# Hybrid attention stream: chunk mask by a full-height matmul, one semaphore per bias-table reload, explicit nops after waits, accumulation flags in the sample stick-breaking scores

A Trainium2 kernel in raw Bass, reviewed for correctness before it was run.

## The reference

~~~python
import math, functools
import jax, jax.numpy as jnp
from jax import lax
import numpy as np
D_MODEL = 1024
BATCH = 1
SEQ = 512
DEPTH = 2
DEC_BATCH = 1
DEC_SEQ = 32
PAST_LEN = 256
CHUNK = 64
Q_BLOCK = 128
EPS = 1e-6
H_A = 8
A_NOPE = 64
A_ROPE = 32
A_V = 64
Q_LORA = 384
KV_LORA = 256
ROPE_THETA = 10000.0
H_B = 8
D_B = 64
H_C = 8
D_C = 64
H_IDX = 8
D_IDX = 64
TOPK_MAX = 256
NUM_BUCKETS = 32
MAX_DISTANCE = 256
N_BRANCH = 3
MIX_W = 512
D_FF = 2816
IN_SPLITS = (Q_LORA, KV_LORA, A_ROPE,
             H_B * D_B, H_B * D_B, H_B * D_B,
             H_C * D_C, D_C, D_C, H_IDX * D_IDX, D_IDX, H_IDX,
             D_MODEL, D_MODEL, D_MODEL)
IN_OFFSETS = tuple(int(o) for o in np.cumsum(IN_SPLITS)[:-1])
N_IN = int(sum(IN_SPLITS))
kernel_name = 'hybrid_mla_stickbreak_dsa_stream'
def rmsnorm(x, g):
    xf = x.astype(jnp.float32)
    y = xf * lax.rsqrt(jnp.mean(xf * xf, axis=-1, keepdims=True) + EPS)
    return (y * g.astype(jnp.float32)).astype(x.dtype)
def rope(x, pos):
    half = x.shape[-1] // 2
    inv = ROPE_THETA ** (-jnp.arange(half, dtype=jnp.float32) / half)
    ang = pos.astype(jnp.float32)[:, None] * inv[None, :]
    ang = ang.reshape((1, ang.shape[0]) + (1,) * (x.ndim - 3) + (half,))
    c, s = jnp.cos(ang), jnp.sin(ang)
    xf = x.astype(jnp.float32)
    x1, x2 = xf[..., :half], xf[..., half:]
    return jnp.concatenate([x1 * c - x2 * s, x1 * s + x2 * c], axis=-1).astype(x.dtype)
def chunk_visible(q_pos, k_pos):
    return (k_pos // CHUNK) <= (q_pos // CHUNK)
def t5_bucket(rel):
    nb = NUM_BUCKETS // 2
    max_exact = nb // 2
    ret = jnp.where(rel > 0, nb, 0)
    n = jnp.abs(rel)
    nf = jnp.maximum(n, 1).astype(jnp.float32)
    large = max_exact + (jnp.log(nf / max_exact) / math.log(MAX_DISTANCE / max_exact)
                         * (nb - max_exact)).astype(jnp.int32)
    large = jnp.minimum(large, nb - 1)
    return ret + jnp.where(n < max_exact, n, large)
def sweep(attend, q_args, kv_args, q_pos, k_pos):
    t_q = q_pos.shape[0]
    if t_q <= Q_BLOCK:
        return attend(q_args, kv_args, q_pos, k_pos)
    past = k_pos.shape[0] - t_q
    outs = []
    for s in range(0, t_q, Q_BLOCK):
        e = min(s + Q_BLOCK, t_q)
        outs.append(attend(tuple(a[:, s:e] for a in q_args),
                           tuple(a[:, :past + e] for a in kv_args),
                           q_pos[s:e], k_pos[:past + e]))
    return jnp.concatenate(outs, axis=1)
def mla_attend(q_args, kv_args, q_pos, k_pos):
    q_nope, q_rope = q_args
    k_nope, k_rope, v = kv_args
    s = (jnp.einsum('bqhd,bkhd->bhqk', q_nope, k_nope)
         + jnp.einsum('bqhd,bkd->bhqk', q_rope, k_rope)).astype(jnp.float32)
    s = s * (A_NOPE + A_ROPE) ** -0.5
    s = jnp.where(chunk_visible(q_pos[:, None], k_pos[None, :]), s, -jnp.inf)
    p = jax.nn.softmax(s, axis=-1)
    return jnp.einsum('bhqk,bkhd->bqhd', p.astype(v.dtype), v)
def sb_attend(q_args, kv_args, q_pos, k_pos):
    (q,) = q_args
    k, v = kv_args
    z = jnp.einsum('bqhd,bkhd->bhqk', q, k).astype(jnp.float32) * D_B ** -0.5
    strict = k_pos[None, :] < q_pos[:, None]
    log_beta = jax.nn.log_sigmoid(z)
    log_keep = jnp.where(strict, jax.nn.log_sigmoid(-z), 0.0)
    log_stick = lax.cumsum(log_keep, axis=3, reverse=True) - log_keep
    a = jnp.where(strict, jnp.exp(log_beta + log_stick), 0.0)
    return jnp.einsum('bhqk,bkhd->bqhd', a, v.astype(jnp.float32)).astype(v.dtype)
def dsa_attend(topk, rel_bias, q_args, kv_args, q_pos, k_pos):
    q, qi, wi = q_args
    k, v, ki = kv_args
    vis = chunk_visible(q_pos[:, None], k_pos[None, :])
    rel = jax.nn.relu(jnp.einsum('bqhd,bkd->bqhk', qi, ki).astype(jnp.float32) * D_IDX ** -0.5)
    score = jnp.einsum('bqhk,bqh->bqk', rel, wi.astype(jnp.float32) * H_IDX ** -0.5)
    score = jnp.where(vis[None], score, -jnp.inf)
    kk = min(topk, k_pos.shape[0])
    _, sel = lax.top_k(score, kk)
    gather = jax.vmap(lambda a, i: a[i])
    k_sel = gather(k, sel)
    v_sel = gather(v, sel)
    pos_sel = k_pos[sel]
    valid = chunk_visible(q_pos[None, :, None], pos_sel)
    bias = rel_bias[t5_bucket(pos_sel - q_pos[None, :, None])]
    logits = (jnp.einsum('bqhd,bqjd->bhqj', q, k_sel).astype(jnp.float32) * D_C ** -0.5
              + jnp.moveaxis(bias.astype(jnp.float32), -1, 1))
    logits = jnp.where(valid[:, None], logits, -jnp.inf)
    p = jax.nn.softmax(logits, axis=-1)
    return jnp.einsum('bhqj,bqjd->bqhd', p.astype(v.dtype), v_sel)
def ffn_half(x, pre_g, w_up, w_down, post_g):
    h = rmsnorm(x, pre_g)
    gate, up = jnp.split(h @ w_up, 2, axis=-1)
    y = (jax.nn.silu(gate) * up) @ w_down
    return x + 0.5 * rmsnorm(y, post_g)
def mixer(x, l, past, P, rel_bias):
    b, t, _ = x.shape
    p_len = 0 if past is None else past[0].shape[1]
    q_pos = p_len + jnp.arange(t, dtype=jnp.int32)
    k_pos = jnp.arange(p_len + t, dtype=jnp.int32)
    u = rmsnorm(x, P['mix_pre_gain'][l])
    (q_lat, kv_lat, k_r, q_b, k_b, v_b, q_c, k_c, v_c, q_i, k_i, w_i,
     g_a, g_b, g_c) = jnp.split(u @ P['w_in'][l], IN_OFFSETS, axis=-1)
    c_q = rmsnorm(q_lat, P['mla_q_norm'][l])
    qa = (c_q @ P['w_mla_uq'][l]).reshape(b, t, H_A, A_NOPE + A_ROPE)
    qa_nope, qa_rope = qa[..., :A_NOPE], rope(qa[..., A_NOPE:], q_pos)
    c_kv = rmsnorm(kv_lat, P['mla_kv_norm'][l])
    k_rope = rope(k_r, q_pos)
    new_rows = (c_kv, k_rope,
                k_b.reshape(b, t, H_B, D_B), v_b.reshape(b, t, H_B, D_B),
                k_c, v_c, k_i)
    if past is None:
        full = new_rows
    else:
        full = tuple(jnp.concatenate([pa, nr], axis=1) for pa, nr in zip(past, new_rows))
    ckv_all, krope_all, kb_all, vb_all, kc_all, vc_all, ki_all = full
    kv = (ckv_all @ P['w_mla_ukv'][l]).reshape(b, -1, H_A, A_NOPE + A_V)
    o_a = sweep(mla_attend, (qa_nope, qa_rope),
                (kv[..., :A_NOPE], krope_all, kv[..., A_NOPE:]), q_pos, k_pos)
    o_b = sweep(sb_attend, (q_b.reshape(b, t, H_B, D_B),), (kb_all, vb_all), q_pos, k_pos)
    topk = min(TOPK_MAX, k_pos.shape[0] // 4)
    o_c = sweep(functools.partial(dsa_attend, topk, rel_bias),
                (q_c.reshape(b, t, H_C, D_C), q_i.reshape(b, t, H_IDX, D_IDX), w_i),
                (kc_all, vc_all, ki_all), q_pos, k_pos)
    w_br = P['w_branch'][l]
    merged = (jax.nn.sigmoid(g_a) * (o_a.reshape(b, t, MIX_W) @ w_br[0])
              + jax.nn.sigmoid(g_b) * (o_b.reshape(b, t, MIX_W) @ w_br[1])
              + jax.nn.sigmoid(g_c) * (o_c.reshape(b, t, MIX_W) @ w_br[2]))
    y = merged @ P['w_o'][l]
    return x + rmsnorm(y, P['mix_post_gain'][l]), new_rows
def trunk(x, past, P, rel_bias):
    rows = []
    for l in range(DEPTH):
        x = ffn_half(x, P['ffn_pre_gain'][l, 0], P['w_ffn_up'][l, 0],
                     P['w_ffn_down'][l, 0], P['ffn_post_gain'][l, 0])
        x, new = mixer(x, l, None if past is None else past[l], P, rel_bias)
        x = ffn_half(x, P['ffn_pre_gain'][l, 1], P['w_ffn_up'][l, 1],
                     P['w_ffn_down'][l, 1], P['ffn_post_gain'][l, 1])
        rows.append(new)
    return x, tuple(jnp.stack(group) for group in zip(*rows))
def setup_inputs(seed: int = 0) -> dict:
    key = jax.random.key(seed)
    ks = jax.random.split(key, 24)
    def nrm(k, shape, scale):
        return jax.random.normal(k, shape, jnp.float32) * scale
    def gain(k, shape):
        return 1.0 + 0.02 * jax.random.normal(k, shape, jnp.float32)
    return {
        'x_prompt': nrm(ks[0], (BATCH, SEQ, D_MODEL), 1.0),
        'x_sample': nrm(ks[1], (DEC_BATCH, DEC_SEQ, D_MODEL), 1.0),
        'cache_mla_ckv': nrm(ks[2], (DEPTH, DEC_BATCH, PAST_LEN, KV_LORA), 1.0),
        'cache_mla_krope': nrm(ks[3], (DEPTH, DEC_BATCH, PAST_LEN, A_ROPE), 1.0),
        'cache_sb_k': nrm(ks[4], (DEPTH, DEC_BATCH, PAST_LEN, H_B, D_B), 1.0),
        'cache_sb_v': nrm(ks[5], (DEPTH, DEC_BATCH, PAST_LEN, H_B, D_B), 1.0),
        'cache_dsa_k': nrm(ks[6], (DEPTH, DEC_BATCH, PAST_LEN, D_C), 1.0),
        'cache_dsa_v': nrm(ks[7], (DEPTH, DEC_BATCH, PAST_LEN, D_C), 1.0),
        'cache_dsa_kidx': nrm(ks[8], (DEPTH, DEC_BATCH, PAST_LEN, D_IDX), 1.0),
        'rel_bias': nrm(ks[9], (NUM_BUCKETS, H_C), 0.3),
        'ffn_pre_gain': gain(ks[10], (DEPTH, 2, D_MODEL)),
        'w_ffn_up': nrm(ks[11], (DEPTH, 2, D_MODEL, 2 * D_FF), D_MODEL ** -0.5),
        'w_ffn_down': nrm(ks[12], (DEPTH, 2, D_FF, D_MODEL), D_FF ** -0.5),
        'ffn_post_gain': gain(ks[13], (DEPTH, 2, D_MODEL)),
        'mix_pre_gain': gain(ks[14], (DEPTH, D_MODEL)),
        'w_in': nrm(ks[15], (DEPTH, D_MODEL, N_IN), D_MODEL ** -0.5),
        'mla_q_norm': gain(ks[16], (DEPTH, Q_LORA)),
        'w_mla_uq': nrm(ks[17], (DEPTH, Q_LORA, H_A * (A_NOPE + A_ROPE)), Q_LORA ** -0.5),
        'mla_kv_norm': gain(ks[18], (DEPTH, KV_LORA)),
        'w_mla_ukv': nrm(ks[19], (DEPTH, KV_LORA, H_A * (A_NOPE + A_V)), KV_LORA ** -0.5),
        'w_branch': nrm(ks[20], (DEPTH, N_BRANCH, MIX_W, D_MODEL), MIX_W ** -0.5),
        'w_o': nrm(ks[21], (DEPTH, D_MODEL, D_MODEL), D_MODEL ** -0.5),
        'mix_post_gain': gain(ks[22], (DEPTH, D_MODEL)),
    }
def reference(x_prompt, x_sample, cache_mla_ckv, cache_mla_krope, cache_sb_k, cache_sb_v,
              cache_dsa_k, cache_dsa_v, cache_dsa_kidx, rel_bias,
              ffn_pre_gain, w_ffn_up, w_ffn_down, ffn_post_gain,
              mix_pre_gain, w_in, mla_q_norm, w_mla_uq, mla_kv_norm, w_mla_ukv,
              w_branch, w_o, mix_post_gain):
    P = dict(ffn_pre_gain=ffn_pre_gain, w_ffn_up=w_ffn_up, w_ffn_down=w_ffn_down,
             ffn_post_gain=ffn_post_gain, mix_pre_gain=mix_pre_gain, w_in=w_in,
             mla_q_norm=mla_q_norm, w_mla_uq=w_mla_uq, mla_kv_norm=mla_kv_norm,
             w_mla_ukv=w_mla_ukv, w_branch=w_branch, w_o=w_o, mix_post_gain=mix_post_gain)
    y_prompt, (p_ckv, p_krope, p_sbk, p_sbv, p_dk, p_dv, p_dki) = trunk(x_prompt, None, P, rel_bias)
    caches = (cache_mla_ckv, cache_mla_krope, cache_sb_k, cache_sb_v,
              cache_dsa_k, cache_dsa_v, cache_dsa_kidx)
    past = [tuple(c[l] for c in caches) for l in range(DEPTH)]
    y_sample, (s_ckv, s_krope, s_sbk, s_sbv, s_dk, s_dv, s_dki) = trunk(x_sample, past, P, rel_bias)
    return (y_prompt, y_sample,
            p_ckv, p_krope, p_sbk, p_sbv, p_dk, p_dv, p_dki,
            s_ckv, s_krope, s_sbk, s_sbv, s_dk, s_dv, s_dki)
_drawn_inputs = setup_inputs
def setup_inputs(seed=0):
    import zlib
    import numpy as np
    out = dict(_drawn_inputs(seed))
    spreads = {}
    factors = {'mla_q_norm': 6.367, 'mla_kv_norm': 2.973}
    for name, (base, spread) in spreads.items():
        noise = np.random.default_rng([zlib.crc32(name.encode()), seed]).standard_normal(out[name].shape)
        drawn = base * np.exp(spread * noise) if base else spread * noise
        out[name] = __import__('jax').numpy.asarray(drawn.astype(out[name].dtype))
    for name, factor in factors.items():
        out[name] = (out[name] * factor).astype(out[name].dtype)
    return out
~~~

## The kernel before

This version failed with a data race:

~~~text
PsumBankConflict: PSUM bank conflict (core 0): PE WRITE(PS) and the earlier PE WRITE(PS) both use PSUM bank 1, partitions 0-31, and nothing orders them: the earlier instruction is PE instruction #1954 and engine PE is only synchronized with PE instructions through #1950. PSUM collision: two Tensor Engine matmuls from different row tiles (stationary operands at SBUF partitions 32 and 0, tiling mode 32x128) write the same PSUM bank quadrant (partitions 0-127 and 0-127) without ordering. The PE array runs different row tiles of one tiling mode concurrently; on trn2 this is NRT error 1004 (PSUM_COLLISION) at 4 or more fp32 columns per matmul and silently wrong sums at 1-2 columns. Order the two with a semaphore wait, or put them on different banks. (neuron-cc's scheduler fences such pairs, in a pass concourse does not run; Tile serializes the accesses to each PSUM bank.)
Prior Instruction I-3077 :  PE Matmult wait:S[probs_ready]>=R[PE_tmp_3074] out=[dt.float32@PS_set+512:[[4096, 128], [1, 128]]] in=[dt.float32@arena_set+1026088:[[31572, 32], [1, 128]], dt.float32@arena_set+1026888:[[31572, 32], [1, 128]]] start_tensor_calc=True stop_tensor_calc=False tile_size=(32, 128) tile_position=(32, 0) 
Current Instruction I-3079 :  PE Matmult out=[dt.float32@PS_set+512:[[4096, 128], [1, 128]]] in=[dt.float32@cst_set+768:[[896, 1], [1, 128]], dt.float32@cst_set+640:[[896, 1], [1, 128]]] start_tensor_calc=False stop_tensor_calc=True tile_size=(32, 128) tile_position=(0, 0)  update:S[s_done]++1
~~~

Parts that the change does not touch are left out, as marked.

~~~python
import math
from contextlib import ExitStack
import numpy as np
import concourse.bass as bass
from concourse import mybir
F32 = mybir.dt.float32
BF16 = mybir.dt.bfloat16
ALU = mybir.AluOpType
ACT = mybir.ActivationFunctionType
AX_X = mybir.AxisListType.X
P = 128
DEPTH, D, D_FF = 2, 1024, 2816
SEQ, NEW, PAST = 512, 32, 256
TOK = SEQ + NEW
HALF = TOK // 2
NKEY = SEQ + PAST + NEW
KEY_NEW = SEQ + PAST
CHUNK, QB = 64, 128
NBLK = SEQ // QB
H, DH, ROPE = 8, 64, 32
Q_LORA, KV_LORA = 384, 256
MIX = H * DH
KD, KF = D // P, D_FF // P
KQ, KKV = Q_LORA // P, KV_LORA // P
EPS = 1e-6
TOPK = min(256, SEQ // 4)
TOPK_S = min(256, (PAST + NEW) // 4)
BIG = 1.0e30
LOWEST = -3.0e38
SCALE_A = (64 + 32) ** -0.5
SCALE_C = DH ** -0.5
SCALE_I = DH ** -0.5 * H ** -0.5
NREL = 640
W_S = PAST + NEW
SLOT = 2048
NSLOT = 4
CH_FFN = KF + 2 * KD
CH_MIX = 48
CH_LAYER = 2 * CH_FFN + CH_MIX
assert CH_LAYER % NSLOT == 0
CH_A, CH_M, CH_B = 0, CH_FFN, CH_FFN + CH_MIX
T_FFN = (2 * KF + KD) // 2
T_MIX = 51
T_LAYER = 2 * T_FFN + T_MIX
T_A, T_M, T_B = 0, T_FFN, T_FFN + T_MIX
NORMS = {"pre_a": (0, 0, 8), "post_a": (1, 8, 8), "mix": (2, 16, 8), "q": (3, 24, 3), "kv": (4, 27, 2),
         "mix_post": (5, 29, 8), "pre_b": (6, 37, 8), "post_b": (7, 45, 8)}
N_NORM, N_SQ = 8, 53
UNITS = [(p, s, e) for p in range(4) for s in range(NBLK) for e in range(2)] + [(4, 4, 0), (4, 4, 1)]
N_UNIT = 2 * len(UNITS)
N_PAIR = 10
N_B = H * NBLK
MASK_AT = [0, 128, 384, 768, 1280]
MASK_W = [128, 256, 384, 512, W_S]
ACC_AT = {1: 0, 2: 256, 3: 640, 4: 1152}
def mixer_tiles():
    t = ["kI"] + [f"qI{i}" for i in range(4)] + ["kC"] + [f"v{i}" for i in range(5)]
    t += [f"qC{i}" for i in range(4)] + [f"qB{i}" for i in range(4)] + [f"kB{i}" for i in range(4)]
    t += ["kr", "krs"] + [f"ql{i}" for i in range(KQ)] + [f"kv{i}" for i in range(KKV)]
    t += [f"uq{i}" for i in range(4)] + ["qr0", "qs0", "qr1", "qs1"]
    t += [f"kA{i}" for i in range(4)] + [f"vA{i}" for i in range(4)]
    for n in range(KD):
        t += [f"g0_{n}", f"b0_{n}", f"g1_{n}", f"b1_{n}", f"g2_{n}", f"b2_{n}"]
    return t + [f"wo{n}" for n in range(KD)]
TILES = mixer_tiles()
assert len(TILES) == 2 * T_MIX
TILE = {name: i for i, name in enumerate(TILES)}
MIX_CHUNKS = ([("w_in", i, 2048, TILES[2 * i + 1]) for i in range(3)]
              + [("w_vb", 0, 2048, "v4"), ("w_vb", 1, 2048, "v4"), ("w_vc", 0, 576, "v4")]
              + [("w_in", 3 + i, 2048 if i < 9 else 1024, TILES[min(12 + 2 * i, 29)]) for i in range(10)]
              + [("w_uq", 0, 1536, "uq3"), ("w_uq", 1, 1536, "qs1"), ("w_ukn", 0, 1024, "kA3"), ("w_ukv", 0, 1024, "vA3")]
              + [("w_mg", 3 * n + b, 1536, f"b{b}_{n}") for n in range(KD) for b in range(3)]
              + [("w_out", i, 2048, f"wo{2 * i + 1}") for i in range(4)])
assert len(MIX_CHUNKS) == CH_MIX
def build(nc, d):
    with ExitStack() as ctx:
        def sb(name, shape, dt=F32):
            return ctx.enter_context(nc.sbuf_tensor(name, shape, dt))
        def sem(name):
            return ctx.enter_context(nc.semaphore(name))
        PS = ctx.enter_context(nc.psum_tensor("PS", [P, 8, 512], F32))
        xT = sb("xT", [P, KD, TOK])
        uT = sb("uT", [P, KD, SEQ + P])
        ring = sb("ring", [P, NSLOT, SLOT])
        cst = sb("cst", [P, 7, P])
        ropes = sb("ropes", [P, 2, TOK])
        gain = sb("gain", [P, DEPTH, N_SQ])
        g_now = sb("g_now", [P, N_SQ])
        sq = sb("sq", [P, 2, TOK])
        rstd = sb("rstd", [P, TOK])
        eps_c = sb("eps_c", [P, 1])
        m8 = sb("m8", [P, 8])
        cnt = sb("cnt", [P, 4])
        mx = sb("mx", [P, 2])
        nbias = sb("nbias", [P, 2])
        sums = sb("sums", [P, 2, 8])
        rinv = sb("rinv", [P, 2, 8])
        ARENA = 28472 + 3100
        arena = sb("arena", [P, ARENA])
        ones, neg_ones, neg_tri, ident, sb_mask = (cst[:, i, :] for i in range(5))
        row_lo, key_hi = cst[0:1, 5, :], cst[0:1, 6, :]
        def region(at, *shape):
            n = int(np.prod(shape))
            v = arena[:, at:at + n]
            if len(shape) == 2:
                v = v.rearrange("p (a b) -> p a b", a=shape[0])
            return v
        act_f = region(0, KF, TOK)
        y_f = region(KF * TOK, KD, TOK)
        qI = region(0, 4, SEQ + P)
        qAn = region(0, 4, TOK)
        kI = region(2560, NKEY)
        VB = region(3360, 7, 512)
        VC = region(6944, 7, DH)
        wI = region(7392, 5, H)
        kC = region(7432, NKEY)
        qC = region(8232, 4, TOK)
        qB = region(10408, 4, TOK)
        kB = region(12584, 4, NKEY)
        kr = region(15784, NKEY)
        qAr = region(16584, 2, TOK)
        kA = region(17672, 4, NKEY)
        VA = region(20872, 7, 512)
        msk = arena[:, 24456:24456 + 784].bitcast(BF16)
        WK = 25240
        ql = region(WK, KQ, TOK)
        ckv = region(WK + KQ * TOK, KKV, NKEY)
        XW = WK + KQ * TOK + KKV * NKEY
# ... lines 129 to 141 left out
        OT = region(WK + 2048, 2, 512)
        T5 = region(WK + 3072, 4, 512)
        T5s = region(WK + 5120, 2, W_S)
        assert WK + 6332 <= ARENA
        topw_tab = region(0, NREL)
        onehot = region(NREL, NREL)
        relb = region(2 * NREL, H)
        merged = region(17672, KD, TOK)
        y_m = region(3360, KD, TOK)
        sig = region(WK, 2, TOK)
        mt = region(WK + 2 * TOK, 2, TOK)
        S = {n: sem(n) for n in (
            "consts_in", "x_in", "gain_in", "table_out", "table_in", "gain_now", "xnew", "hready", "sq_ready", "sq_used",
            "root", "inv", "yscaled", "cache_in", "rows_out", "y_out", "idx_done", "idx_rel", "idx_acc",
            "sel_ready", "lat_ready", "rope_step", "qr_ready", "dve_step", "act_step", "sb_done", "sb_soft",
            "sb_sp_ready", "sb_cum", "sb_a_ready", "sb_pv", "sb_out", "s_done", "bias_ready", "probs_ready",
            "pt_done", "pt_copied", "pv_done", "heads_normed", "ot_done", "branch_out", "t5_in", "t5s_in",
            "merge_ready", "merge_step", "init_ready", "tab_ps", "tab_sb", "latsq")}
        done = [sem("tile_done0"), sem("tile_done1")]
        vacated = [sem("tile_vacated0"), sem("tile_vacated1")]
        loaded = [sem(f"slot_loaded{i}") for i in range(NSLOT)]
        blk = ctx.enter_context(nc.Block())
        def alone(eng):
            eng.wait_ge(S["consts_in"], 32)
        def unit(u):
            return PS[:, 2 * u:2 * u + 2, :]
        def turn_of(name):
            return T_M + TILE[name] // 2
        def keys(s):
            return (SEQ, W_S) if s == 4 else (0, QB * (s + 1))
        def key_tiles(s):
            k0, w = keys(s)
            return [(k0 + 128 * t, min(128, w - 128 * t), 128 * t, (4 + t) if s == 4 else t)
                    for t in range((w + 127) // 128)]
        def copy_probs(eng, copy, n0, i):
            eng.wait_ge(S["pt_done"], n0 + i + 3)
            eng.wait_ge(S["pv_done"], n0 + i + 1)
            tiles = key_tiles(UNITS[i][1])
            full = [t for t in tiles if t[1] == P]
            ins = copy(probT[:, i % 2, 0:P * len(full)], PS[:, 2 + i % 2, 0:P * len(full)])
            for _, m, at, _ in tiles[len(full):]:
                ins = copy(probT[0:m, i % 2, at:at + P], PS[0:m, 2 + i % 2, at:at + P])
            ins.then_inc(S["pt_copied"], 1)
        @blk.sync
        def _(sp):
            sp.dma_start(xT[:], d["x"]).then_inc(S["x_in"], 16)
            sp.dma_start(cst[:], d["cst"]).then_inc(S["consts_in"], 16)
            sp.dma_start(gain[:], d["gains"]).then_inc(S["gain_in"], 16)
            def load(src, n, ch):
                slot = ch % NSLOT
                sp.dma_start(ring[:, slot, 0:n], src).then_inc(loaded[slot], 16)
            def one(name, l, i):
                return d[name][bass.ds(l, 1), bass.ds(i, 1)].rearrange("l c p n -> p (l c n)")
            def consumed(l, u, turn):
                sp.wait_ge(done[u], l * T_LAYER + turn + 1)
            for f in range(NSLOT):
                load(one("w_up", 0, f), 2048, f)
            sp.dma_start(ropes[:], d["ropes"]).then_inc(S["consts_in"], 16)
            def ffn(l, ab, t0, c0, after):
                w0 = ab * KF
# ... lines 202 to 230 left out
                ffn(l, 0, T_A, CH_A, lambda j, ch: load(one(MIX_CHUNKS[j][0], l, MIX_CHUNKS[j][1]), 2048, ch))
                mixer(l)
                ffn(l, 1, T_B, CH_B, lambda j, ch: load(one("w_up", l * -1 + (DEPTH - 1), j), 2048, ch))
            sp.wait_ge(S["xnew"], 8 + DEPTH * 24)
            sp.dma_start(d["y"], xT[:]).then_inc(S["y_out"], 16)
            sp.wait_ge(S["y_out"], 16)
            for i in range(NSLOT):
                sp.wait_ge(loaded[i], 16 * (DEPTH * CH_LAYER // NSLOT + 1))
        N_ROWS = 12
        N_CACHE = 7
        @blk.gpsimd
        def _(pool):
            pool.wait_ge(S["tab_sb"], 1)
            pool.dma_start(d["t5"], topw_tab[0:H, :].unsqueeze(1).broadcast_to([H, P, NREL])).then_inc(S["table_out"], 16)
            pool.wait_ge(S["table_out"], 16)
            def toeplitz(h, rows, c0, n):
                return bass.AP(d["t5"].tensor, h * P * NREL + c0 + P - 1, [[NREL - 1, rows], [1, n]])
            with pool.Fori(0, DEPTH) as l:
                def cached(dst, name):
                    pool.dma_start(dst, d[name][bass.ds(l, 1)].rearrange(
                        "l p a b -> p (l a) b" if len(dst.shape) == 3 else "l p a b -> p (l a b)")).then_inc(S["cache_in"], 16)
                pool.wait_ge(S["xnew"], l * 24 + 16)
                alone(pool)
                cached(kI[:, SEQ:KEY_NEW], "c_kidx")
                cached(kC[:, SEQ:KEY_NEW], "c_dsk")
                cached(VC[:, 4:6, :], "c_dsv")
                cached(kB[:, :, SEQ:KEY_NEW], "c_sbk")
                cached(VB[:, 4:6, :], "c_sbv")
                cached(kr[:, SEQ:KEY_NEW], "c_kr")
                cached(ckv[:, :, SEQ:KEY_NEW], "c_ckv")
                def row(name, src):
                    dst = d[name][bass.ds(l, 1)]
                    dst = dst.rearrange("l p a b -> p (l a) b" if len(src.shape) == 3 else "l p a b -> p (l a b)")
                    pool.dma_start(dst, src).then_inc(S["rows_out"], 16)
                def evacuated(name):
                    pool.wait_ge(vacated[TILE[name] % 2], l * T_LAYER + turn_of(name) + 3)
                    alone(pool)
                evacuated("kI")
                row("p_ki", kI[0:DH, 0:SEQ])
# ... lines 270 to 278 left out
                evacuated("kB3")
                evacuated("kB2")
                row("p_kb", kB[:, :, 0:SEQ])
                row("s_kb", kB[:, :, KEY_NEW:NKEY])
                pool.wait_ge(S["rope_step"], l * 3 + 3)
                alone(pool)
                pool.dma_start(d["o_kr"][bass.ds(l, 1)].rearrange("l p b -> p (l b)")[:, 0:SEQ], kr[0:ROPE, 0:SEQ]).then_inc(S["rows_out"], 16)
                pool.dma_start(d["o_kr"][bass.ds(l, 1)].rearrange("l p b -> p (l b)")[:, SEQ:TOK], kr[0:ROPE, KEY_NEW:NKEY]).then_inc(S["rows_out"], 16)
                pool.wait_ge(S["lat_ready"], l * 7 + 7)
                alone(pool)
                row("p_ckv", ckv[:, :, 0:SEQ])
                row("s_ckv", ckv[:, :, KEY_NEW:NKEY])
                pool.wait_ge(S["sb_out"], l * 5 + 5)
                alone(pool)
                for h in range(4):
                    pool.dma_start(T5[:, h, :], toeplitz(h, P, 0, 512)).then_inc(S["t5_in"], 16)
                for h in range(H):
                    j, g = h % 4, h // 4
                    pool.dma_start(T5s[32 * j:32 * j + 32, g, :], toeplitz(h, NEW, 128, W_S)).then_inc(S["t5s_in"], 16)
                for h in range(4, H):
                    pool.wait_ge(S["bias_ready"], l * N_UNIT + 34 + 8 * ((h - 4) // 2 + 1))
                    alone(pool)
                    pool.dma_start(T5[:, h % 4, :], toeplitz(h, P, 0, 512)).then_inc(S["t5_in"], 16)
            pool.wait_ge(S["rows_out"], 16 * 14 * DEPTH)
        @blk.tensor
        def _(pe):
            mm = nc.tensor.matmul
            pe.sem_inc(vacated[0], 2)
            pe.sem_inc(vacated[1], 2)
            pe.sem_inc(S["sq_used"], 2)
            pe.sem_inc(S["root"], 1)
            for n in ("idx_rel", "idx_acc", "probs_ready", "pt_done", "pt_copied", "pv_done", "heads_normed",
                      "ot_done", "branch_out"):
                pe.sem_inc(S[n], 2)
            pe.sem_inc(S["sb_a_ready"], 4)
            pe.sem_inc(S["sb_pv"], 2)
            pe.wait_ge(S["table_in"], 32)
            for c in range(2):
                last = mm(PS[0:H, c, 0:320], relb[0:32, :], onehot[0:32, 320 * c:320 * c + 320], start=True, stop=True)
            last.then_inc(S["tab_ps"], 1)
            pe.wait_ge(S["tab_sb"], 1)
            pe.wait_ge(S["consts_in"], 32)
            def chunk(l, ch, i=0):
                pe.wait_ge(loaded[ch % NSLOT], (l * (CH_LAYER // NSLOT) + ch // NSLOT + i + 1) * 16)
                return ring[:, ch % NSLOT, :]
            def open_tile(l, u, turn):
                pe.wait_ge(vacated[u], l * T_LAYER + turn + 2)
            def product(u, steps, n=(0, HALF, TOK), first=True, last=True, m=P):
                ins = None
                for s, (w, x) in enumerate(steps):
                    for b in range(2):
                        ins = mm(PS[0:m, 2 * u + b, 0:n[b + 1] - n[b]], w, x[:, n[b]:n[b + 1]],
                                 start=first and s == 0, stop=last and s == len(steps) - 1)
                if last:
                    ins.then_inc(done[u], 1)
            def square_sum(l, norm, k):
# ... lines 335 to 338 left out
                for b in range(2):
                    ins = mm(PS[:, 4 + b, 0:HALF], ones, sq[:, k % 2, HALF * b:HALF * b + HALF],
                             start=k == 0, stop=k == K - 1)
                ins.then_inc(S["sq_used"], 1)
# ... lines 343 to 383 left out
            def mixer(l):
# ... lines 385 to 412 left out
                for s in range(1, 5):
                    k0, w = keys(s)
                    for h in range(H):
                        r = 64 * (h % 2)
                        pe.wait_ge(S["idx_rel"], l * 32 + i + 1)
                        mm(PS[:, 6 + i % 2, 0:w], qI[r:r + 64, h // 2, P * s:P * s + P], kI[r:r + 64, k0:k0 + w],
                           start=True, stop=True).then_inc(S["idx_done"], 1)
                        i += 1
                for i in range(10):
# ... lines 422 to 457 left out
                attend(l, 1)
                pe.wait_ge(S["branch_out"], l * N_PAIR + N_PAIR + 2)
                alone(pe)
                with pe.Fori(0, 2) as i:
# ... lines 462 to 479 left out
            def branch_b(l):
                def scores(t):
# ... lines 482 to 486 left out
                    mm(PS[:, t % 4, 0:P], ident, sb_mask, start=False, stop=True,
                       skip_group_check=True).then_inc(S["sb_done"], 1)
                def cumulate(t):
                    h, j = t // 4, 3 - t % 4
                    w = SEQ - P * j
                    pe.wait_ge(S["sb_sp_ready"], l * (N_B + 3) + t + 1)
                    for i in range(3, j, -1):
                        at = 128 * ((3 - i) * (4 - i) // 2)
                        wi = SEQ - P * i
                        mm(PS[:, t % 4, (i - j) * P:w], neg_ones, sb_sp[:, h % 2, at:at + wi], start=False, stop=False,
                           skip_group_check=True)
                    at = 128 * ((3 - j) * (4 - j) // 2)
                    mm(PS[:, t % 4, 0:w], neg_tri, sb_sp[:, h % 2, at:at + w], start=False, stop=True,
                       skip_group_check=True).then_inc(S["sb_cum"], 1)
                def values(h):
                    r = 64 * (h % 2)
# ... lines 503 to 506 left out
                    for j in range(4):
                        at = 128 * ((3 - j) * (4 - j) // 2)
                        ins = mm(PS[r:r + 64, 4 + (h // 2) % 2, P * j:SEQ], VB[:, j, DH * h:DH * h + DH],
                                 sb_a[:, h % 2, at:at + SEQ - P * j], start=j == 0, stop=j == 3, skip_group_check=True)
                    ins.then_inc(S["sb_pv"], 1)
                for t in range(N_B):
                    scores(t)
                    if t >= 2:
                        cumulate(t - 2)
                    if t >= 6 and (t - 6) % 4 == 0:
                        values((t - 6) // 4)
                cumulate(N_B - 2)
                cumulate(N_B - 1)
                values(H - 1)
                pe.wait_ge(S["sb_a_ready"], l * (N_B + 3) + N_B + 4)
                pe.wait_ge(S["sb_out"], l * 5 + 4)
                alone(pe)
                tiles = [(2, KEY_NEW, NEW), (1, SEQ + P, P), (0, SEQ, P)]
                for kt, k0, m in tiles:
                    for h in range(H):
                        r = 64 * (h % 2)
                        ins = mm(PS[0:m, 2 * kt + h % 2, 32 * (h // 2):32 * (h // 2) + 32], kB[r:r + 64, h // 2, k0:k0 + m],
                                 qB[r:r + 64, h // 2, SEQ:TOK], start=True, stop=kt != 2, skip_group_check=True)
                    if kt == 2:
                        for b in range(2):
                            for j in range(4):
                                ins = mm(PS[0:m, 4 + b, 32 * j:32 * j + 32], ident[0:NEW, 0:NEW], sb_mask[0:NEW, 0:NEW],
                                         start=False, stop=True, skip_group_check=True)
                    ins.then_inc(S["sb_done"], 1)
                for n, (kt, k0, m) in enumerate(tiles):
                    pe.wait_ge(S["sb_sp_ready"], l * (N_B + 3) + N_B + n + 1)
                    alone(pe)
                    for b in range(2):
                        for n2 in range(n):
                            m2 = tiles[n2][2]
                            mm(PS[0:m, 2 * kt + b, 0:P], neg_ones[0:m2, 0:m], sb_sp[0:m2, 0, 256 * n2 + P * b:256 * n2 + P * b + P],
                               start=False, stop=False, skip_group_check=True)
                        ins = mm(PS[0:m, 2 * kt + b, 0:P], neg_tri[0:m, 0:m], sb_sp[0:m, 0, 256 * n + P * b:256 * n + P * b + P],
                                 start=False, stop=True, skip_group_check=True)
                    ins.then_inc(S["sb_cum"], 1)
                pe.wait_ge(S["sb_a_ready"], l * (N_B + 3) + N_B + 3 + 4)
                alone(pe)
                for h in range(H):
                    r = 64 * (h % 2)
                    for n in (2, 1, 0):
                        kt, k0, m = tiles[n]
                        ins = mm(PS[r:r + 64, 6, 32 * (h // 2):32 * (h // 2) + 32], VB[0:m, 4 + kt, DH * h:DH * h + DH],
                                 sb_a[0:m, 0, 256 * n + P * (h % 2) + 32 * (h // 2):256 * n + P * (h % 2) + 32 * (h // 2) + 32],
                                 start=n == 2, stop=n == 0, skip_group_check=True)
                ins.then_inc(S["sb_pv"], 1)
                pe.wait_ge(S["sb_out"], l * 5 + 5)
            def attend(l, c):
                V = (VA, VC)[c]
                n0, q0 = l * N_UNIT + c * 34, l * N_PAIR + 5 * c
                def scores(i):
                    p, s, e = UNITS[i]
                    k0, w = keys(s)
                    pe.wait_ge(S["probs_ready"], n0 + i + 1)
                    if s == 4:
                        alone(pe)
                    bank = i % 2
                    if s < 4:
                        h = 2 * p + e
                        r, r4 = 64 * e, 32 * (h % 4)
                        out = PS[:, bank, 0:w]
                        if c == 0:
                            mm(out, qAr[r4:r4 + 32, h // 4, P * s:P * s + P], kr[r4:r4 + 32, 0:w], start=True, stop=False,
                               skip_group_check=True)
                            mm(out, qAn[r:r + 64, p, P * s:P * s + P], kA[r:r + 64, p, 0:w], start=False, stop=False,
                               skip_group_check=True)
                            mm(PS[:, bank, w - P:w], row_lo, key_hi, start=False, stop=True,
                               skip_group_check=True).then_inc(S["s_done"], 1)
                        else:
                            mm(out, qC[r:r + 64, p, P * s:P * s + P], kC[r:r + 64, 0:w], start=True,
                               stop=True).then_inc(S["s_done"], 1)
                        return
                    for j in range(4):
                        h = 4 * e + j
                        r = 64 * (h % 2)
                        out = PS[32 * j:32 * j + 32, bank, 0:w]
                        if c == 0:
                            mm(out, qAn[r:r + 64, h // 2, SEQ:TOK], kA[r:r + 64, h // 2, k0:k0 + w], start=True, stop=False,
                               skip_group_check=True)
                        else:
                            ins = mm(out, qC[r:r + 64, h // 2, SEQ:TOK], kC[r:r + 64, k0:k0 + w], start=True, stop=True)
                    if c == 0:
                        for j in range(4):
                            out = PS[32 * j:32 * j + 32, bank, 0:w]
                            ins = mm(out, qAr[32 * j:32 * j + 32, e, SEQ:TOK], kr[32 * j:32 * j + 32, k0:k0 + w], start=False,
                                     stop=True, skip_group_check=True)
                    ins.then_inc(S["s_done"], 1)
                def transposes(i):
                    pe.wait_ge(S["probs_ready"], n0 + i + 3)
                    pe.wait_ge(S["pt_copied"], n0 + i + 1)
                    alone(pe)
                    for _, m, at, _ in key_tiles(UNITS[i][1]):
                        ins = nc.tensor.transpose(PS[0:m, 2 + i % 2, at:at + P], prob[:, i % 2, at:at + m], ident)
                    ins.then_inc(S["pt_done"], 1)
                def values(i):
                    p, s, e = UNITS[i]
                    pe.wait_ge(S["pt_copied"], n0 + i + 3)
                    if (s, e) in ((0, 0), (4, 0)):
                        pe.wait_ge(S["heads_normed"], q0 + p + 1)
                    if s == 4:
                        alone(pe)
                    bank = 4 + (5 * c + p) % 2
                    tiles = key_tiles(s)
                    for j in range(1 if s < 4 else 4):
                        h = 2 * p + e if s < 4 else 4 * e + j
                        out = PS[:, bank, P * s + DH * e:P * s + DH * e + DH] if s < 4 else PS[32 * j:32 * j + 32, bank, DH * e:DH * e + DH]
                        hv = DH * h if c == 0 else 0
                        for n, (_, m, at, vt) in enumerate(tiles):
                            pt = probT[0:m, i % 2, at:at + P] if s < 4 else probT[0:m, i % 2, at + 32 * j:at + 32 * j + 32]
                            ins = mm(out, pt, V[0:m, vt, hv:hv + DH], start=n == 0, stop=n == len(tiles) - 1)
                    ins.then_inc(S["pv_done"], 1)
                def turn_pair(p):
                    q = 5 * c + p
                    pe.wait_ge(S["heads_normed"], q0 + p + 3)
                    pe.wait_ge(S["branch_out"], q0 + p + 1)
                    alone(pe)
                    if p < 4:
                        for s in range(NBLK):
                            ins = nc.tensor.transpose(PS[:, 6 + q % 2, P * s:P * s + P], OT[:, q % 2, P * s:P * s + P], ident)
                    else:
                        for e in range(2):
                            ins = nc.tensor.transpose(PS[0:DH, 6 + q % 2, P * e:P * e + P], OT[:, q % 2, DH * e:DH * e + DH], ident)
                    ins.then_inc(S["ot_done"], 1)
                n = len(UNITS)
                ends = {7: 0, 15: 1, 23: 2, 31: 3, 33: 4}
# ... lines 636 to 650 left out
        N_ACT = 70
        @blk.scalar
        def _(act):
            A = nc.scalar.activation
# ... lines 655 to 778 left out
            def branch_b(l):
# ... lines 780 to 797 left out
                def out_pair(p):
                    act.wait_ge(S["sb_pv"], l * 9 + 2 * p + 4)
                    A(qB[:, p, 0:SEQ], PS[:, 4 + p % 2, :], ACT.Copy).then_inc(S["sb_out"], 1)
                for t in range(N_B + 2):
                    if t < N_B:
# ... lines 803 to 821 left out
                act.wait_ge(S["sb_pv"], l * 9 + 8 + 3)
                A(qB[:, :, SEQ:TOK], PS[:, 6, 0:P].rearrange("p (a b) -> p a b", a=4), ACT.Copy).then_inc(S["sb_out"], 1)
            def attend(l, c):
                n0, q0 = l * N_UNIT + c * 34, l * N_PAIR + 5 * c
                dst = (qAn, qC)[c]
                def softmax(i):
# ... lines 828 to 831 left out
                    if (s, e) in ((0, 0), (4, 0)):
                        act.wait_ge(S["heads_normed"], q0 + p + 1)
                    if c == 0:
                        act.wait_ge(S["pt_done"], n0 + i + 1)
                        src = PS[:, i % 2, 0:w]
                    else:
# ... lines 838 to 843 left out
                def out_pair(p):
                    q = 5 * c + p
                    act.wait_ge(S["ot_done"], q0 + p + 3)
                    if p < 4:
                        A(dst[:, p, 0:SEQ], PS[:, 6 + q % 2, :], ACT.Copy).then_inc(S["branch_out"], 1)
                        return
                    for e in range(2):
                        ins = A(dst[DH * e:DH * e + DH, :, SEQ:TOK],
                                PS[0:DH, 6 + q % 2, 0:2 * P].rearrange("p (a e b) -> p e a b", a=4, e=2)[:, e], ACT.Copy)
                    ins.then_inc(S["branch_out"], 1)
                n = len(UNITS)
                ends = {7: 0, 15: 1, 23: 2, 31: 3, 33: 4}
# ... lines 856 to 867 left out
        N_DVE = [None]
        @blk.vector
        def _(dve):
            V = nc.vector
            V.memset(eps_c[:], EPS).then_inc(S["init_ready"], 1)
            V.memset(msk[:, 0:P], 0.0).then_inc(S["init_ready"], 1)
            dve.wait_ge(S["init_ready"], 2)
            V.memset(msk[0:CHUNK, CHUNK:P], -BIG).then_inc(S["init_ready"], 1)
            dve.wait_ge(S["x_in"], 16)
            dve.sem_inc(S["xnew"], 8)
            dve.wait_ge(S["gain_in"], 16)
            dve.wait_ge(S["consts_in"], 32)
            per = DVE_STEPS
            count = [0]
# ... lines 882 to 988 left out
            def select(l, s):
# ... lines 990 to 1004 left out
                link(l, V.tensor_tensor(wk, wk, cu, ALU.add))
                V.tensor_scalar(msk[:, MASK_AT[s]:MASK_AT[s] + w], wk, -1.0, BIG, ALU.add, ALU.mult).then_inc(S["sel_ready"], 1)
                dve.wait_ge(S["sel_ready"], l * 4 + s)
                alone(dve)
# ... lines 1009 to 1017 left out
            def branch_b(l):
                nb = l * (N_B + 3)
                for t in range(N_B + 3):
# ... lines 1021 to 1028 left out
                    else:
                        n = t - N_B
                        kt, m = 2 - n, (NEW, P, P)[n]
                        if n == 0:
                            dve.wait_ge(S["sb_cum"], nb + N_B)
                        V.scalar_tensor_tensor(out=sb_sp[0:m, 0, 256 * n:256 * n + 256].rearrange("p (a b) -> p a b", a=2),
                                               in0=PS[0:m, 2 * kt:2 * kt + 2, 0:P], scalar=0.0,
                                               in1=sb_e[0:m, t % 2, 0:2 * P].rearrange("p (a b) -> p a b", a=2),
                                               op0=ALU.max, op1=ALU.add).then_inc(S["sb_sp_ready"], 1)
                dve.wait_ge(S["sb_out"], l * 5 + 5)
            def attend(l, c):
                n0, q0 = l * N_UNIT + c * 34, l * N_PAIR + 5 * c
                def bias(i):
                    p, s, e = UNITS[i]
                    w = keys(s)[1]
                    x = PS[:, i % 2, 0:w]
                    dve.wait_ge(S["s_done"], n0 + i + 1)
                    dve.wait_ge(S["probs_ready"], n0 + i + 1)
                    if c == 1:
                        h = 2 * p + e
                        if s == 0:
                            dve.wait_ge(S["t5_in"], (l * 8 + (4 if h < 4 else 2 * (h // 2) + 2)) * 16)
                        if s == 4 and e == 0:
                            dve.wait_ge(S["t5s_in"], (l * 8 + 8) * 16)
                        t5 = T5[:, h % 4, 384 - P * s:384 - P * s + w] if s < 4 else T5s[:, e, :]
                        dve.wait_ge(S["pt_done"], n0 + i + 1)
                        x = prob[:, i % 2, 0:w]
                        link(l, V.scalar_tensor_tensor(out=x, in0=PS[:, i % 2, 0:w], scalar=SCALE_C, in1=t5, op0=ALU.mult,
                                                       op1=ALU.add))
                        link(l, V.tensor_tensor(x, x, msk[:, MASK_AT[s]:MASK_AT[s] + w], ALU.add))
                    link(l, V.tensor_reduce(mx[:, i % 2:i % 2 + 1], x, AX_X, ALU.max))
                    V.tensor_scalar(nbias[:, i % 2:i % 2 + 1], mx[:, i % 2:i % 2 + 1], -SCALE_A if c == 0 else -1.0, None,
                                    ALU.mult).then_inc(S["bias_ready"], 1)
                def normalise(p, i):
                    q = 5 * c + p
                    n = 8 if p < 4 else 2
                    dve.wait_ge(S["pv_done"], n0 + i + 3)
                    dve.wait_ge(S["probs_ready"], n0 + i + 3)
                    dve.wait_ge(S["ot_done"], q0 + p + 1)
                    link(l, V.reciprocal(rinv[:, q % 2, 0:n], sums[:, q % 2, 0:n]))
                    V.tensor_tensor(OT[:, q % 2, 0:n * DH].rearrange("p (a b) -> p a b", a=n),
                                    PS[:, 4 + q % 2, 0:n * DH].rearrange("p (a b) -> p a b", a=n),
                                    rinv[:, q % 2, 0:n].unsqueeze(2).broadcast_to([P, n, DH]), ALU.mult).then_inc(S["heads_normed"], 1)
                n = len(UNITS)
                ends = {7: 0, 15: 1, 23: 2, 31: 3, 33: 4}
# ... lines 1074 to 1085 left out
                ffn(l, T_B, "pre_b", "post_b", 2)
                assert count[0] == per, count[0]
DVE_STEPS = (1 + 1 + sum(2 * (k // 8) - 1 + 7 for k in (TOPK, TOPK, TOPK, TOPK_S)) + 1
             + len(UNITS) * (1 + 3) + N_PAIR)
def t5_buckets():
    rel = np.arange(NREL) - (SEQ - 1)
    nb, max_exact = 16, 8
    n = np.abs(rel)
    large = max_exact + (np.log(np.maximum(n, 1).astype(np.float32) / np.float32(max_exact)) / np.float32(math.log(256 / max_exact))
                         * np.float32(nb - max_exact)).astype(np.int32)
    return np.where(rel > 0, nb, 0) + np.where(n < max_exact, n, np.minimum(large, nb - 1))
def shape_constants():
    onehot = np.zeros((32, NREL), np.float32)
    onehot[t5_buckets(), np.arange(NREL)] = 1
    k, q = np.arange(P)[:, None], np.arange(P)[None, :]
    cst = np.zeros((P, 7, P), np.float32)
    cst[:, 0] = 1
    cst[:, 1] = -1
    cst[:, 2] = np.where(k >= q, -1, 0)
    cst[:, 3] = np.eye(P)
    cst[:, 4] = np.where(k >= q, -BIG, 0)
    cst[0, 5, :CHUNK] = 1
    cst[0, 6, CHUNK:] = -BIG
    pos = np.concatenate([np.arange(SEQ), PAST + np.arange(NEW)]).astype(np.float32)
    half = ROPE // 2
    inv = np.float32(10000.0) ** (-np.arange(half, dtype=np.float32) / np.float32(half))
    ang = pos[None, :] * inv[:, None]
    c, s = np.cos(ang), np.sin(ang)
    ropes = np.stack([np.tile(np.concatenate([c, c]), (4, 1)), np.tile(np.concatenate([-s, s]), (4, 1))], axis=1)
    return onehot, cst, np.ascontiguousarray(ropes.astype(np.float32))
def kernel(**inputs):
    from concourse import bacc as _bacc
    from concourse.bass_utils import run_bass_kernel_spmd as _run
    a = {k: np.asarray(v) for k, v in inputs.items()}
    L = DEPTH
    onehot, cst, ropes = shape_constants()
    at = np.concatenate([[0], np.cumsum([384, 256, 32, 512, 512, 512, 512, 64, 64, 512, 64, 8, 1024, 1024, 1024])])
    part = {n: np.arange(at[i], at[i + 1]) for i, n in enumerate(
# ... lines 1124 to 1129 left out
    def tiles(w, n):
        k = w.shape[1]
        return w.reshape(L, k, P, n, P).transpose(0, 3, 2, 1, 4).reshape(L, n, P, k * P)
    def groups(w, g):
        n, f = w.shape[1], w.shape[3]
        return w.reshape(L, n // g, g, P, f).transpose(0, 1, 3, 2, 4).reshape(L, n // g, P, g * f)
    uq = a["w_mla_uq"].reshape(L, KQ, P, H * 96)
    h = np.arange(H)[:, None]
# ... lines 1138 to 1184 left out
    dram = {k[3:]: nc.dram_tensor(k, v.shape, F32, kind="ExternalInput").ap() for k, v in arrays.items()}
    dram |= {k: nc.dram_tensor(f"out_{k}", v, F32, kind="ExternalOutput").ap() for k, v in outs.items()}
    dram["t5"] = nc.dram_tensor("t5_by_distance", (H, P, NREL), F32, kind="Internal").ap()
# ... lines 1188 to 1202 left out
~~~

## The change

The change removes the PSUM conflict in the MLA scores by adding the chunk mask as `ident` times a 128x128 `chunk_mask`, in place of a one-row outer product in row tile 0. It gives each group of relative-bias table loads its own semaphore, so that a wait counts only the DMAs it is meant for. In the sample part of the stick-breaking branch only the first matmul of each bank opens the accumulation, so later masks and cumulative sums add to all heads' scores. The filler wait in `alone` becomes an unfused nop.

~~~diff
--- before.py
+++ after.py
@@ -81,9 +81,9 @@
         PS = ctx.enter_context(nc.psum_tensor("PS", [P, 8, 512], F32))
         xT = sb("xT", [P, KD, TOK])
         uT = sb("uT", [P, KD, SEQ + P])
         ring = sb("ring", [P, NSLOT, SLOT])
-        cst = sb("cst", [P, 7, P])
+        cst = sb("cst", [P, 6, P])
         ropes = sb("ropes", [P, 2, TOK])
         gain = sb("gain", [P, DEPTH, N_SQ])
         g_now = sb("g_now", [P, N_SQ])
         sq = sb("sq", [P, 2, TOK])
@@ -96,10 +96,9 @@
         sums = sb("sums", [P, 2, 8])
         rinv = sb("rinv", [P, 2, 8])
         ARENA = 28472 + 3100
         arena = sb("arena", [P, ARENA])
-        ones, neg_ones, neg_tri, ident, sb_mask = (cst[:, i, :] for i in range(5))
-        row_lo, key_hi = cst[0:1, 5, :], cst[0:1, 6, :]
+        ones, neg_ones, neg_tri, ident, sb_mask, chunk_mask = (cst[:, i, :] for i in range(6))
         def region(at, *shape):
             n = int(np.prod(shape))
             v = arena[:, at:at + n]
             if len(shape) == 2:
@@ -154,16 +153,16 @@
             "consts_in", "x_in", "gain_in", "table_out", "table_in", "gain_now", "xnew", "hready", "sq_ready", "sq_used",
             "root", "inv", "yscaled", "cache_in", "rows_out", "y_out", "idx_done", "idx_rel", "idx_acc",
             "sel_ready", "lat_ready", "rope_step", "qr_ready", "dve_step", "act_step", "sb_done", "sb_soft",
             "sb_sp_ready", "sb_cum", "sb_a_ready", "sb_pv", "sb_out", "s_done", "bias_ready", "probs_ready",
-            "pt_done", "pt_copied", "pv_done", "heads_normed", "ot_done", "branch_out", "t5_in", "t5s_in",
+            "pt_done", "pt_copied", "pv_done", "heads_normed", "ot_done", "branch_out", "t5_in01", "t5_in2", "t5_in3", "t5s_in",
             "merge_ready", "merge_step", "init_ready", "tab_ps", "tab_sb", "latsq")}
         done = [sem("tile_done0"), sem("tile_done1")]
         vacated = [sem("tile_vacated0"), sem("tile_vacated1")]
         loaded = [sem(f"slot_loaded{i}") for i in range(NSLOT)]
         blk = ctx.enter_context(nc.Block())
         def alone(eng):
-            eng.wait_ge(S["consts_in"], 32)
+            eng.nop(nofuse=True)
         def unit(u):
             return PS[:, 2 * u:2 * u + 2, :]
         def turn_of(name):
             return T_M + TILE[name] // 2
@@ -242,8 +241,10 @@
         def _(pool):
             pool.wait_ge(S["tab_sb"], 1)
             pool.dma_start(d["t5"], topw_tab[0:H, :].unsqueeze(1).broadcast_to([H, P, NREL])).then_inc(S["table_out"], 16)
             pool.wait_ge(S["table_out"], 16)
+            def t5_sem(h):
+                return "t5_in01" if h < 4 else f"t5_in{h // 2}"
             def toeplitz(h, rows, c0, n):
                 return bass.AP(d["t5"].tensor, h * P * NREL + c0 + P - 1, [[NREL - 1, rows], [1, n]])
             with pool.Fori(0, DEPTH) as l:
                 def cached(dst, name):
@@ -290,16 +291,16 @@
                 row("s_ckv", ckv[:, :, KEY_NEW:NKEY])
                 pool.wait_ge(S["sb_out"], l * 5 + 5)
                 alone(pool)
                 for h in range(4):
-                    pool.dma_start(T5[:, h, :], toeplitz(h, P, 0, 512)).then_inc(S["t5_in"], 16)
+                    pool.dma_start(T5[:, h, :], toeplitz(h, P, 0, 512)).then_inc(S[t5_sem(h)], 16)
                 for h in range(H):
                     j, g = h % 4, h // 4
                     pool.dma_start(T5s[32 * j:32 * j + 32, g, :], toeplitz(h, NEW, 128, W_S)).then_inc(S["t5s_in"], 16)
                 for h in range(4, H):
                     pool.wait_ge(S["bias_ready"], l * N_UNIT + 34 + 8 * ((h - 4) // 2 + 1))
                     alone(pool)
-                    pool.dma_start(T5[:, h % 4, :], toeplitz(h, P, 0, 512)).then_inc(S["t5_in"], 16)
+                    pool.dma_start(T5[:, h % 4, :], toeplitz(h, P, 0, 512)).then_inc(S[t5_sem(h)], 16)
             pool.wait_ge(S["rows_out"], 16 * 14 * DEPTH)
         @blk.tensor
         def _(pe):
             mm = nc.tensor.matmul
@@ -525,9 +526,9 @@
                 for kt, k0, m in tiles:
                     for h in range(H):
                         r = 64 * (h % 2)
                         ins = mm(PS[0:m, 2 * kt + h % 2, 32 * (h // 2):32 * (h // 2) + 32], kB[r:r + 64, h // 2, k0:k0 + m],
-                                 qB[r:r + 64, h // 2, SEQ:TOK], start=True, stop=kt != 2, skip_group_check=True)
+                                 qB[r:r + 64, h // 2, SEQ:TOK], start=h < 2, stop=kt != 2, skip_group_check=True)
                     if kt == 2:
                         for b in range(2):
                             for j in range(4):
                                 ins = mm(PS[0:m, 4 + b, 32 * j:32 * j + 32], ident[0:NEW, 0:NEW], sb_mask[0:NEW, 0:NEW],
@@ -573,9 +574,9 @@
                             mm(out, qAr[r4:r4 + 32, h // 4, P * s:P * s + P], kr[r4:r4 + 32, 0:w], start=True, stop=False,
                                skip_group_check=True)
                             mm(out, qAn[r:r + 64, p, P * s:P * s + P], kA[r:r + 64, p, 0:w], start=False, stop=False,
                                skip_group_check=True)
-                            mm(PS[:, bank, w - P:w], row_lo, key_hi, start=False, stop=True,
+                            mm(PS[:, bank, w - P:w], ident, chunk_mask, start=False, stop=True,
                                skip_group_check=True).then_inc(S["s_done"], 1)
                         else:
                             mm(out, qC[r:r + 64, p, P * s:P * s + P], kC[r:r + 64, 0:w], start=True,
                                stop=True).then_inc(S["s_done"], 1)
@@ -1046,9 +1047,12 @@
                     dve.wait_ge(S["probs_ready"], n0 + i + 1)
                     if c == 1:
                         h = 2 * p + e
                         if s == 0:
-                            dve.wait_ge(S["t5_in"], (l * 8 + (4 if h < 4 else 2 * (h // 2) + 2)) * 16)
+                            if h < 4:
+                                dve.wait_ge(S["t5_in01"], (l * 4 + 4) * 16)
+                            else:
+                                dve.wait_ge(S[f"t5_in{h // 2}"], (l * 2 + 2) * 16)
                         if s == 4 and e == 0:
                             dve.wait_ge(S["t5s_in"], (l * 8 + 8) * 16)
                         t5 = T5[:, h % 4, 384 - P * s:384 - P * s + w] if s < 4 else T5s[:, e, :]
                         dve.wait_ge(S["pt_done"], n0 + i + 1)
@@ -1097,16 +1101,15 @@
 def shape_constants():
     onehot = np.zeros((32, NREL), np.float32)
     onehot[t5_buckets(), np.arange(NREL)] = 1
     k, q = np.arange(P)[:, None], np.arange(P)[None, :]
-    cst = np.zeros((P, 7, P), np.float32)
+    cst = np.zeros((P, 6, P), np.float32)
     cst[:, 0] = 1
     cst[:, 1] = -1
     cst[:, 2] = np.where(k >= q, -1, 0)
     cst[:, 3] = np.eye(P)
     cst[:, 4] = np.where(k >= q, -BIG, 0)
-    cst[0, 5, :CHUNK] = 1
-    cst[0, 6, CHUNK:] = -BIG
+    cst[:, 5] = np.where((k < CHUNK) & (q >= CHUNK), -BIG, 0)
     pos = np.concatenate([np.arange(SEQ), PAST + np.arange(NEW)]).astype(np.float32)
     half = ROPE // 2
     inv = np.float32(10000.0) ** (-np.arange(half, dtype=np.float32) / np.float32(half))
     ang = pos[None, :] * inv[:, None]
~~~

## The check

The check is the build for the chip, then a run in the instruction-level simulator with its race detector on. The run must end, and the outputs must be finite and agree with the reference within bounds. The ways it can end:

A. it passes
B. a data race: two accesses to the same memory (SBUF, PSUM or DRAM) that nothing orders, a PSUM bank conflict among them
C. a semaphore race: a wait that different increments can meet, or an increment or clear that is not ordered with a wait and can change what the wait sees
D. deadlock or hang: instructions wait on each other for ever, whether the build finds the cycle, the simulator stops, or the run times out
E. NaN or inf turns up in an output or on the way
F. wrong values: finite, but they differ from the reference by more than the check allows
G. a read of memory that was never written or still holds another tile's data, or an access out of bounds
H. the build refuses the kernel: no space, an operand or instruction that the hardware rules do not allow, or a check of the builder such as low-precision accumulation
I. the chip stops the program with an error

## The review, before the run

**MLA score bank, the reported conflict.** For `s < 4` the three writers of bank `i % 2` are now `qAr` (K=32, row tile `32*(h%4)`), `qAn` (K=64, row `64*e`) and `ident` (K=128). The report concerns row tiles of one tiling mode, and these are three modes.
- The old report paired matmuls with a K=64 one between them, so for the race detector an intervening mode does not order anything. Earlier units in the same bank therefore matter.
- The K=32 row changes only with the pair. Unit 9 (head 3, row 96) follows unit 7 (head 1, row 32) in bank 1.
- `pe.wait_ge(S["probs_ready"], n0 + i + 1)` with the initial 2 means softmax(i-2) is done, and that follows the last matmul of unit i-2. Ordered.
- K=64 rows are `64*e` and `i % 2 == e`, so each bank sees one row.
- For `s == 4` different row tiles go to different quadrants `32*j`. The later `qAr` pass is K=32 on its own quadrant. Safe.
- `values` and the transposes always start at row 0. Safe.

**Mask content.** `ident.T @ chunk_mask` gives `chunk_mask[q, k]`, which is -BIG for q < 64 and k >= 64. It is added at columns `w - P:w`, the same matrix as the old outer product. The constants are finite, so 0 times -1e30 gives no NaN. `cst` is `[P, 6, P]` on both sides of its DMA, and index 5 is the last.

**Sample branch B flags.** Bank `2*kt + h%2` receives four heads at columns `32*(h//2)`. With `start=h < 2`, heads 0 and 1 clear their banks once, and later heads find clear bits and overwrite. The Trainium skill, "PSUM — Partial Sum Buffer", says a first matmul clears bits over the whole bank in the quadrants it writes. The old form therefore left three of the four column groups unaccumulated.
- Now the mask and the `neg_ones`/`neg_tri` sums add everywhere.
- The value matmuls reopen bank 6 per head, but each head's three steps finish before the next opens in that quadrant. Safe.

**T5 semaphores.** Heads 0-3 add 64 per layer to `t5_in01`, and the wait is `(l * 4 + 4) * 16`. Heads 4,5 add 32 to `t5_in2` and heads 6,7 add 32 to `t5_in3`, with waits `(l * 2 + 2) * 16`. Every wait needs all of its own DMAs, so heads 6,7 can no longer satisfy a wait meant for 4,5.
- Slot reuse: the Pool waits for `bias_ready` 34+8 (units 0-7, heads 0,1) before slots 0,1, and 34+16 before slots 2,3. DVE has finished reading by then.
- Layer 1 loads wait for `sb_out` of layer 1, long after the layer 0 waits. Safe.
- The Toeplitz offsets `511 - 128s - r + k` and `255 - r + k` match the relative distance, and the largest index is 638 of 640.

**`alone`.** The nop no longer waits for `consts_in`. PE and DVE each have their own `wait_ge(S["consts_in"], 32)` before use, and the Pool's shown code does not read `cst` or `ropes`. The preceding wait still blocks the sequencer. The `nofuse` argument must exist in the builder.

**Rest of `attend`.** The failing run stopped at unit 1 of the first MLA pass, so everything later is unproved by that run.
- `pt_done`, `pt_copied`, `pv_done`, `heads_normed`, `ot_done` and `branch_out` all start at 2, and the waits with +1 and +3 give two-deep reuse. The per-layer totals are 68 units and 10 pairs.
- `out_pair` overwrites `qAn`/`qC` of pair p only after `ot_done`, which follows that pair's score matmuls in PE order.
- The head order in the `p == 4` rearrange works out as column 32h.

**Least trust:** the omitted loops that interleave `scores`, `transposes`, `copy_probs` and `values`. If two engines shared `pt_copied` within one pass, copy(i+1) could meet the wait for copy(i). Nothing shown says that they do.

A 58%, B 14%, C 8%, D 4%, E 2%, F 9%, G 2%, H 3%, I 0%

Forecast: A

## The result

The version passed the check.

## Why

**The bank that failed before.** The earlier run decides this place. The report's first operands lie at `arena_set+1026088` and `+1026888`. With a row of 31572, that is partition 32 at columns 15784 (`kr`) and 16584 (`qAr`, head group 0, first block). The output is `PS_set+512`, bank 1, 128 columns wide, so this is unit 1: p=0, s=0, head 1. The other party reads `cst_set+768` and `+640`, the old `key_hi` and `row_lo` on one partition. It ran as row tile 0 of the 32-row mode. Unit 0 uses row 0 for both matmuls, which is why unit 1 was the first to conflict.

The new line `mm(PS[:, bank, w - P:w], ident, chunk_mask, start=False, stop=True,` contracts over all 128 partitions. The three writers of a unit with `s < 4` now have 32, 64 and 128 rows, so no two are different row tiles of one mode. Between units with `s < 4` that share a bank, the K=32 row changes only with the pair: for example unit 7 (row 32), then unit 9 (row 96), both in bank 1. `pe.wait_ge(S["probs_ready"], n0 + i + 1)`, with the semaphore started at 2, needs units 0 to 7 to be through softmax before unit 9. A mask kept on partition 0 alone would bring the reported conflict back.

**The mask's values.** Scores hold queries on partitions and keys on columns. `cst[:, 5] = np.where((k < CHUNK) & (q >= CHUNK), -BIG, 0)` has `k` as its partition index, so it hides late keys from early queries. Despite the variable names, this is the right way round. Swapping the two comparisons would give finite wrong values (not run).

**Sample stick-breaking.** Each bank takes four heads at columns 0, 32, 64 and 96. `start=h < 2` opens each bank once, and later heads find clear bits and overwrite. With `start=True` on every head, only columns 96-127 would keep their bits. The mask, in the banks of `kt == 2`, and the first cumulative matmul, in the other banks, would then replace the other scores instead of adding to them. The earlier run stopped in the race, so it never compared these values (not run).

**Bias tables.** Under the old single counter, heads 4,5 waited for 96 in layer 0. Loads for heads 6,7 are released at `bias_ready` 50, which the vector engine reaches after unit 15 and before its unit 16 wait. All four loads could then be in flight on one counter. The Trainium skill, "DMA: Bandwidth & Descriptors", says early engine completions of one transfer can fill the count for another. Now `t5_in2` and `t5_in3` each get 32 per layer and their waits need all of it. `t5_in01` gets 64 and its wait needs 64. Slot reuse stays ordered, because 34+8 and 34+16 cover the units of heads 0,1 and 2,3.

**The filler.** `eng.nop(nofuse=True)` drops a wait on `consts_in`. The tensor and vector blocks have their own `wait_ge(S["consts_in"], 32)`.

**Not settled.** The changes came together, so no run shows which of them, besides the mask, was needed. The interleaving loops, most of the scalar block and part of the arena layout are left out. For those, only the pass speaks.

## On a chip

The Trainium skill, "PSUM — Partial Sum Buffer", measures collisions between row tiles of one tiling mode; nothing shown measures matmuls of 32, 64 and 128 rows following each other into one bank without a wait. The same page says the chip raises no error when accumulation bits are cleared wrongly, so the sample branch needs a comparison with the reference there too.

## The review in hindsight

The forecast was right. The step that decided it was not stopping at the three matmuls of one unit: "an intervening mode does not order anything. Earlier units in the same bank therefore matter." That led to units 7 and 9, where the K=32 row changes from 32 to 96 in the same bank, and to the `probs_ready` count that orders them.

The second sound step was checking each table wait against the full total of its own semaphore, together with the slot reuse limits of 34+8 and 34+16.

There is one real gap. The paragraph on `alone` clears the tensor, vector and Pool engines of the lost `consts_in` wait but says nothing of the scalar engine, whose block is mostly left out. It should have stood among the open places. The doubt kept about two engines sharing `pt_copied` was fair, since the calling lines are not printed; the pass closes it only by its result.

## What to carry to other kernels

When small-K matmuls add into one PSUM bank, list the start partition and row count of every stationary operand and the quadrants it writes. Two different row tiles of one mode that write one quadrant of the bank with nothing ordering them conflict, and the race detector reports them even with a matmul of another mode between them. Repeat the list across consecutive users of the bank, and find the semaphore that separates them. When several heads share a bank by columns and later matmuls still add to all of them, check that the accumulation is opened on the first write to each quadrant and not again before those additions. Give DMAs that may be in flight together on one semaphore a wait that needs all of their increments.
